# A change to a kernel

A Trainium2 kernel in Tile for eight cores. Each change is traced through the code before it is run; then its result is given, and at the end why.

## The inputs

From the reference program:

~~~python
D_MODEL = 1024
BATCH = 1
SEQ = 256
DEPTH = 2
MEM_LEN = 256
POOL_WIDTH = D_MODEL // 2
POOL_GROUPS = 4
POOL_WINDOWS = (2, 4, 8, 16)
POOL_GROUP_IN = POOL_WIDTH // POOL_GROUPS
POOL_GROUP_OUT = D_MODEL // POOL_GROUPS
CONV_WIDTH = D_MODEL // 2
CONV_KERNEL = 31
IN_COLS = POOL_WIDTH + 2 * CONV_WIDTH + 2 * D_MODEL
N_XHEADS = 4
XHEAD_DIM = D_MODEL // N_XHEADS
D_FF = 2816
N_EXPERTS = 8
TOP_K = 2
N_DENSE = (DEPTH + 1) // 2
N_MOE = DEPTH // 2
EPS = 1e-6
kernel_name = "hybrid_pool_conformer_xattn_moe_trunk"
_drawn_inputs = setup_float32
def setup_float32(seed: int = 0) -> dict:
    key = jax.random.key(0)
    ks = iter(jax.random.split(key, 32))
    f32 = jnp.float32
    def w(shape, fan_in):
        return jax.random.normal(next(ks), shape, f32) * (fan_in ** -0.5)
    def gain(shape):
        return 1.0 + 0.01 * jax.random.normal(next(ks), shape, f32)
    def bias(shape):
        return 0.01 * jax.random.normal(next(ks), shape, f32)
    return {
        "x": jax.random.normal(next(ks), (BATCH, SEQ, D_MODEL), f32),
        "mem": jax.random.normal(next(ks), (BATCH, MEM_LEN, D_MODEL), f32),
        "g_mix": gain((DEPTH, D_MODEL)),
        "w_in": w((DEPTH, D_MODEL, IN_COLS), D_MODEL),
        "w_pool": w((DEPTH, POOL_GROUPS, POOL_GROUP_IN, POOL_GROUP_OUT), POOL_GROUP_IN),
        "pool_scale": 1.0 + 0.02 * jax.random.normal(next(ks), (DEPTH, D_MODEL), f32),
        "w_dw": w((DEPTH, CONV_KERNEL, 1, CONV_WIDTH), CONV_KERNEL),
        "b_dw": bias((DEPTH, CONV_WIDTH)),
        "conv_ln_g": gain((DEPTH, CONV_WIDTH)),
        "conv_ln_b": bias((DEPTH, CONV_WIDTH)),
        "w_conv_out": w((DEPTH, CONV_WIDTH, D_MODEL), CONV_WIDTH),
        "w_mix_out": w((DEPTH, D_MODEL, D_MODEL), D_MODEL),
        "g_xattn": gain((DEPTH, D_MODEL)),
        "g_mem": gain((DEPTH, D_MODEL)),
        "w_xq": w((DEPTH, D_MODEL, D_MODEL), D_MODEL),
        "w_xkv": w((DEPTH, D_MODEL, 2 * D_MODEL), D_MODEL),
        "w_xo": w((DEPTH, D_MODEL, D_MODEL), D_MODEL),
        "g_ffn": gain((DEPTH, D_MODEL)),
        "w_ffn_gu": w((N_DENSE, D_MODEL, 2 * D_FF), D_MODEL),
        "w_ffn_down": w((N_DENSE, D_FF, D_MODEL), D_FF),
        "w_router": w((N_MOE, D_MODEL, N_EXPERTS), D_MODEL),
        "b_router": bias((N_MOE, N_EXPERTS)),
        "w_moe_gu": w((N_MOE, N_EXPERTS, D_MODEL, 2 * D_FF), D_MODEL),
        "w_moe_down": w((N_MOE, N_EXPERTS, D_FF, D_MODEL), D_FF),
        "g_final": gain((D_MODEL,)),
    }
def setup_float32(seed=0):
    import zlib
    import numpy as np
    out = dict(_drawn_inputs(seed))
    spreads = {}
    factors = {'g_mix': 3.067,
     'conv_ln_g': 6.317,
     'conv_ln_b': 4.026,
     'g_xattn': 8.0,
     'g_mem': 8.0,
     'g_final': 185.002,
     'g_ffn': 8.0,
     'b_router': 64.0}
    for name, (base, spread) in spreads.items():
        noise = np.random.default_rng([zlib.crc32(name.encode()), seed]).standard_normal(out[name].shape)
        drawn = base * np.exp(spread * noise) if base else spread * noise
        out[name] = jnp.asarray(drawn.astype(out[name].dtype))
    for name, factor in factors.items():
        out[name] = (out[name] * factor).astype(out[name].dtype)
    return out
def setup_inputs():
    return {k: jnp.asarray(v).astype(jnp.bfloat16) for k, v in setup_float32(0).items()}
~~~

## The kernel

This version passes the check below. Parts that the changes do not touch are left out, as marked.

~~~python
import concourse.bass as bass
import concourse.tile as tile
from concourse import mybir
C8 = ("core_a", "core_b", "hbm")
C4 = ("core_a", "core_b")
BF = mybir.dt.bfloat16
F32 = mybir.dt.float32
FH = mybir.dt.float16
I32 = mybir.dt.int32
ACT = mybir.ActivationFunctionType
ALU = mybir.AluOpType
AX = mybir.AxisListType
GROUPS = [list(range(8))]
EPS = 1e-6
NF = 11
CAP = 128
# ... lines 17 to 37 left out
def kernel(tc, ins, outs):
    nc = tc.nc
    V, S, P, T = nc.vector, nc.scalar, nc.gpsimd, nc.tensor
    dma = nc.sync.dma_start
# ... lines 42 to 44 left out
    half = nc.tensor.partition_id() % 2
    from contextlib import ExitStack
    with ExitStack() as es:
        const = es.enter_context(tc.sbuf_pool(name="const", bufs=1))
        wp = es.enter_context(tc.sbuf_pool(name="wp", bufs=1))
        act = es.enter_context(tc.sbuf_pool(name="act", bufs=1))
        ev2 = es.enter_context(tc.sbuf_pool(name="ev2", bufs=2))
        psp = es.enter_context(tc.psum_pool(name="psp", bufs=6))
        psy = es.enter_context(tc.psum_pool(name="psy", bufs=1))
        def ps(shape, dt=F32):
            n = 1
            for d in shape[1:]:
                n *= d
            t = psp.tile([128, 512 if dt == F32 else 1024], dt, tag="ps", name="ps")
            v = t[0:shape[0], 0:n]
            if len(shape) == 3:
                v = v.rearrange("p (a b) -> p a b", a=shape[1])
# ... lines 62 to 64 left out
        def sb(pool, shape, dt, tag, **kw):
            _n[0] += 1
            if pool is ev2:
                n = 1
                for d in shape[1:]:
                    n *= d
                n *= 4 if dt == F32 else 2
                if n in SHARED:
                    return pool.tile(shape, dt, tag=f"t{n}", bufs=SHARED[n], name=f"{tag}_{_n[0]}")
            return pool.tile(shape, dt, tag=tag, name=f"{tag}_{_n[0]}", **kw)
        queue = []
        def feed(budget, marker=None):
            while queue and budget > 0:
                us, fn = queue.pop(0)
                budget -= us
                d = fn()
                if marker is not None:
                    tc.add_manual_dep(d.ins, marker.ins.name,
                                      mybir.DependencyInfo(mybir.DependencyClass.Sync, mybir.DependencyReason.DATA),
                                      reason="weights behind the exchange")
        def gather(items, budget=0, between=()):
            with tc.collective(replica_groups=GROUPS, shared_outs=[o for o, *_ in items], sems=len(items)) as cc:
                todo = []
# ... lines 88 to 148 stand in the diff
                    W[l][key] = big(shape, "w_in")
                elif key in "kvq":
                    W[l][key] = small(shape, "w_" + key)
                else:
                    W[l][key] = sb(wp, shape, BF, "w_" + key)
            return W[l][key]
        def queue_in(l):
            src = ins["w_in"][l].rearrange("(k p) c -> p k c", p=128)
            for a, b, o in ((128, 192, pid * 64 + 512), (192, 256, pid * 64 + 1024), (256, 384, pid * 128 + 1536),
                            (384, 512, pid * 128 + 2560), (0, 128, grp * 128)):
                later((b - a) / 128 * 1.46, lambda a=a, b=b, o=o: dma(new(l, "in", [128, 8, 512])[:, :, a:b], src[:, :, ds(o, b - a)]))
            later(0.2, lambda: dma(new(l, "pool", [128, 128])[:], ins["w_pool"][l, 0]))
        def queue_kv(l):
            src = ins["w_xkv"][l].rearrange("(k p) c -> p k c", p=128)
            for i, key in enumerate("kv"):
                later(1.56, lambda i=i, key=key: dma(new(l, key, [128, 8, 256])[:], src[:, :, ds(grp * 256 + i * 1024, 256)]))
        def queue_out(l):
            for h in range(2):
                later(0.75, lambda h=h: dma(new(l, "pw", [128, 8, 128])[h * 64:h * 64 + 64],
                                            ins["w_conv_out"][l].rearrange("(k p) c -> p k c", p=64)))
            later(1.46, lambda: dma(new(l, "mix", [128, 8, 128])[:], ins["w_mix_out"][l].rearrange("(k p) c -> p k c", p=128)))
        def queue_qo(l):
            later(1.56, lambda: dma(new(l, "q", [128, 8, 256])[:], ins["w_xq"][l].rearrange("(k p) c -> p k c", p=128)))
            later(1.46, lambda: dma(new(l, "o", [128, 8, 128])[:], ins["w_xo"][l].rearrange("(k p) c -> p k c", p=128)))
        FT = [(0, 128), (128, 128), (256, 96)]
        wgu, wdn = [], []
        def ffn_up(j):
            wgu.append(big([128, 8, 352], "wgu"))
            src = ins["w_ffn_gu"][0].rearrange("(k p) c -> p k c", p=128)
            return dma(wgu[j][:], src[:, :, ds(pid * 352 + j * 2816, 352)])
        def ffn_down(j):
            wdn.append(small([128, 2, 1024], "wdn"))
            if j == 0:
                return dma(wdn[0][:], ins["w_ffn_down"][0, 0:256, :].rearrange("(t p) c -> p t c", p=128))
            return dma(wdn[1][0:96, 0, :], ins["w_ffn_down"][0, 256:352, :])
# ... lines 184 to 189 left out
        def moe_dma(i, part):
            if i not in moe_w:
                moe_w[i] = (big([128, 8, 2, 256], "mgu"), small([128, 2, 1024], "mdn"))
            a, b = moe_w[i]
            c0 = (i % NF) * 256
            if part < 2:
                src = ins["w_moe_gu"][0, 0].rearrange("(k p) c -> p k c", p=128)
                return dma(a[:, :, part, :], src[:, :, part * 2816 + c0:part * 2816 + c0 + 256])
            return dma(b[:], ins["w_moe_down"][0, 0, c0:c0 + 256, :].rearrange("(t p) c -> p t c", p=128))
        def queue_moe(i):
# ... lines 200 to 210 stand in the diff
        queue_ffn()
        ones_f = const.tile([128, 128], F32, name="ones_f")
        P.memset(ones_f[:], 1.0)
        ident_f = const.tile([128, 128], F32, name="ident_f")
        P.affine_select(ident_f[:], ones_f[:], [[-1, 128]], ALU.is_equal, 0.0, base=0, channel_multiplier=1)
        ident = const.tile([128, 128], BF, name="ident")
        P.tensor_copy(ident[:], ident_f[:])
        ident_h = const.tile([128, 128], FH, name="ident_h")
        P.tensor_copy(ident_h[:], ident_f[:])
        tri = const.tile([128, 128], BF, name="tri")
        P.affine_select(tri[:], ones_f[:], [[1, 128]], ALU.is_gt, 0.0, base=0, channel_multiplier=-1)
        mhalf = const.tile([128, 2], F32, name="mhalf")
        P.memset(mhalf[:], -0.5)
        ones = const.tile([128, 128], BF, name="ones")
        P.memset(ones[:], 1.0)
        inv1024 = const.tile([8, 1], F32, name="inv1024")
        P.memset(inv1024[:], 1.0 / 1024.0)
        blk512 = const.tile([128, 2, 64], F32, name="blk512")
        P.memset(blk512[:], 0.0)
        for q in range(2):
            P.memset(blk512[q * 64:q * 64 + 64, q, :], 1.0 / 512.0)
        iota_i = const.tile([128, 256], I32, name="iota_i")
# ... lines 233 to 239 stand in the diff
            V.tensor_copy(vt[i][:], p)
        def col(key, i=0, n=1, p=128):
            part, row = R[key]
            return vt[part][0:p, row + i:row + i + n]
        xT = const.tile([128, 256], F32, name="xT")
# ... lines 245 to 248 left out
        turn(0)
# ... lines 250 to 252 left out
        def pair_tiles(p, shape):
            return [sb(act, [p] + shape, BF, "XP", bufs=4) for h in range(2)]
        def warm(n):
            w = psy.tile([128, 512], F32, name="warm", tag="y0")
            for i in range(n):
                T.matmul(w[:, 0:256], ones[:], warm_x[:], start=True, stop=True)
        def send_x(gcol, pair=True, budget=0, filler=None, between=None):
            if pair:
                xg = [sb(ev2, [128, 256], BF, "xg") for h in range(2)]
                XG = pair_tiles(128, [8, 256])
            else:
                xg = [sb(ev2, [128, 256], FH, "xg")]
                XG = [sb(act, [128, 8, 256], FH, "XP", bufs=4)]
            V.tensor_scalar(xg[0][:], xT[:], gcol, None, op0=ALU.mult)
            sq = sb(ev2, [128, 256], F32, "sq32")
            S.activation(sq[:], xT[:], ACT.Square)
            if pair:
                V.scalar_tensor_tensor(xg[1][:], xT[:], gcol, xg[0][:], op0=ALU.mult, op1=ALU.subtract)
            stp = ps([1, 256])
            T.matmul(stp, ones_f[:, 0:1], sq[:], start=True, stop=True)
            st = sb(ev2, [1, 256], F32, "st")
            V.tensor_copy(st[:], stp)
            ST = sb(ev2, [8, 256], F32, "ST")
            items = [(XG[0][:], xg[0][:], "repeat", AG), (ST[:], st[:], "repeat", "R p f -> S (R p) f")]
            if pair:
                items.append((XG[1][:], xg[1][:], "repeat", AG))
            if filler:
                filler()
            gather(items, budget, [(lambda f=f: f(XG, ST)) for f in between or ()])
            return XG, ST
        def mm_pair(out, w, X, x=lambda X, k: X[:, k, :], hs=(0, 1), ks=range(8)):
            for h in hs:
                for k in ks:
                    T.matmul(out, w(k), x(X[h], k), start=k == 0 and h == 0, stop=k == 7 and h == 1)
        def rsqrt(o, v):
            p, n = v.shape
            V.tensor_scalar(o, v, EPS, None, op0=ALU.add)
            P.tensor_tensor(o, o, mhalf[0:p, 0:n], op=ALU.pow)
        HALVES = [slice(0, 128), slice(128, 256)]
        def rstd_cols(ST, own=False):
            n = 1 if own else 2
            p = ps([128, n])
            for i, s in enumerate(HALVES):
                if own:
                    T.matmul(p, ST[:, s], inv_half[0:8, i:i + 1], start=i == 0, stop=i == 1)
                else:
                    T.matmul(p[:, i:i + 1], ST[:, s], inv1024[0:8, 0:1], start=True, stop=True)
# ... lines 300 to 307 left out
        def rows_bc(dgs):
            o = ps([128, 256])
            T.matmul(o, ones_f[:], dgs[:].rearrange("p t f -> p (t f)"), start=True, stop=True)
            rbc = sb(ev2, [128, 256], F32, "rbc")
# ... lines 312 to 323 stand in the diff
            for k in range(8):
                T.transpose(mp[:, k, :], mn[:, k * 128:(k + 1) * 128], ident_f[0:32, 0:32])
            mt = const.tile([128, 8, 32], F32, name="mt")
            V.tensor_copy(mt[:], mp)
            out = []
            for l in range(2):
                m32 = sb(ev2, [128, 8, 32], F32, "m32")
                V.tensor_tensor(m32[:], mt[:], col("g_mem", l * 8, 8).unsqueeze(2).broadcast_to([128, 8, 32]), op=ALU.mult)
                m = [const.tile([128, 8, 32], FH, name=f"m{l}{h}") for h in range(2)]
                split(m[0][:], m[1][:], m32[:])
                out.append(m)
            return out
        def gather_mem(m, l, budget):
            f = lambda a: a.rearrange("p k t -> p (k t)")
            gather([(MG[l][h][:].rearrange("p r k t -> p r (k t)"), f(m[l][h][:]), "repeat", AG) for h in range(2)], budget)
        KT = [const.tile([128, 2, 2, 256], BF, name=f"KT{l}") for l in range(2)]
        VV = [const.tile([128, 2, 256], FH, name=f"VV{l}") for l in range(2)]
        def keys(l, d):
            p = ps([128, 256])
            mm_pair(p, lambda k: W[l]["k"][:, k, d * 128:(d + 1) * 128], MG[l], lambda X, k: X[:, :, k, :])
            return lambda: split(KT[l][:, d, 0], KT[l][:, d, 1], p)
        def values(l, m):
            p = ps([128, 256])
            for k in range(8):
                T.matmul(p, C["mv"][:, k, m * 128:(m + 1) * 128], W[l]["v"][:, k, :], start=k == 0, stop=k == 7)
            S.copy(VV[l][:, m, :], p)
        diag = []
        C = {}
        def make_diag(l):
            dg = const.tile([128, 16, 128], BF, name=f"diag{l}")
            wd = const.tile([128, 32], F32, name=f"wd{l}")
            V.tensor_scalar(wd[:], col(f"dw{l}", 0, 32), 0.5, None, op0=ALU.mult)
            for q in range(2):
                V.tensor_tensor(dg[:, :, q * 64:q * 64 + 64], id2[:].unsqueeze(1).broadcast_to([128, 16, 64]),
# ... lines 358 to 372 stand in the diff
                V.tensor_scalar(lt[:], dif_f[:], win[:, st:st + 1], None, op0=ALU.is_lt)
# ... lines 374 to 380 stand in the diff
            gcols = lambda j: lambda k: W[l]["in"][:, k, 256 + j * 128:384 + j * 128]
# ... lines 382 to 391 stand in the diff
            if extra:
                extra()
            mm_pair(w["ab"], abw, XG, hs=(1,))
            ab, rtok = w["ab"], w["rtok"]
            rbc = rows_bc(w["dgs"])
            mm_pair(gp[0], gcols(0), XG, hs=(1,))
            a_s = sb(ev2, [64, 256], F32, "a_s")
            b_s = sb(ev2, [64, 256], F32, "b_s")
            V.tensor_tensor(b_s[:], ab[64:128, :], rbc[64:128, :], op=ALU.mult)
            S.activation(b_s[:], b_s[:], ACT.Tanh, scale=0.5)
            V.tensor_tensor(a_s[:], ab[0:64, :], rbc[0:64, :], op=ALU.mult)
# ... lines 403 to 406 left out
            V.scalar_tensor_tensor(u32[:], b_s[:], 1.0, a_s[:], op0=ALU.add, op1=ALU.mult)
            V.tensor_copy(U[0][0:64, 30:286], u32[:])
            S.copy(U[0][64:128, 29:285], u32[:])
# ... lines 410 to 412 left out
            mm_pair(gp[1], gcols(1), XG, hs=(0,))
# ... lines 414 to 417 left out
                             start=h == 0 and j == 0, stop=h == 1 and j == 15)
            gates = [sb(act, [128, 256], F32, f"gate{j}") for j in range(2)]
            V.tensor_tensor(gates[0][:], gp[0], rbc[:], op=ALU.mult)
            S.activation(gates[0][:], gates[0][:], ACT.Tanh, scale=0.5)
# ... lines 422 to 431 stand in the diff
                for t, h, k in ups[a:b]:
                    T.matmul(up[:, t, :], XG[h][:, k, t * 128:(t + 1) * 128], W[l]["in"][:, k, 0:128],
                             start=k == 0 and h == 0, stop=k == 7 and h == 1)
            us = sb(ev2, [128, 2, 2, 128], BF, "us")
            def us_lo(t):
                V.scalar_tensor_tensor(us[:, 1, t, :], up[:, t, :], rtok[:, t:t + 1], us[:, 0, t, :],
# ... lines 438 to 440 left out
            V.tensor_reduce(sr[:], CV[:].rearrange("p r m -> p m r"), axis=AX.X, op=ALU.add)
# ... lines 442 to 444 left out
            V.tensor_tensor(xc[:], CV[:], mu.unsqueeze(1).broadcast_to([128, 8, 16]), op=ALU.subtract)
            up_mm(6, 16)
            xs = sb(ev2, [128, 8, 16], F32, "xs")
            S.activation(xs[:], xc[:], ACT.Square)
            S.mul(us[:, 0, 0, :], up[:, 0, :], rtok[:, 0:1])
            bc = lambda key: col(key, l * 8, 8).unsqueeze(2).broadcast_to([128, 8, 16])
            V.tensor_tensor(xc[:], xc[:], bc("ln_g"), op=ALU.mult)
# ... lines 452 to 458 left out
            S.mul(us[:, 0, 1, :], up[:, 1, :], rtok[:, 1:2])
            rcb = sb(ev2, [16, 2, 64], F32, "rcb")
            V.tensor_copy(rcb[:], rc[:].unsqueeze(2).broadcast_to([16, 2, 64]))
            rs = ps([128, 16])
            T.matmul(rs, rcb[:].rearrange("p a b -> p (a b)"), ident_f[0:16, 0:16], start=True, stop=True)
            V.tensor_tensor(xc[:], xc[:], rs.unsqueeze(1).broadcast_to([128, 8, 16]), op=ALU.mult)
            V.tensor_tensor(xc[:], xc[:], bc("ln_b"), op=ALU.add)
            th = sb(ev2, [128, 8, 16], F32, "th")
            S.activation(th[:], xc[:], ACT.Tanh, scale=0.5)
            us_lo(1)
            v32 = sb(ev2, [128, 128], F32, "v32")
            V.scalar_tensor_tensor(v32[:].rearrange("p (k t) -> p k t", k=8), th[:], 1.0, xc[:], op0=ALU.add, op1=ALU.mult)
# ... lines 471 to 477 stand in the diff
                for t in range(2):
                    T.matmul(pp, us[:, h, t, :], C["band"][:, t, :], start=h == 0 and t == 0, stop=h == 1 and t == 1)
            if l == 1:
                k0 = keys(l, 0)
            pl = sb(ev2, [128, 2, 256], BF, "pl")
            pl32 = sb(ev2, [128, 256], F32, "pl32")
            V.tensor_tensor(pl32[:], pp, C["icnt"][:], op=ALU.mult)
# ... lines 485 to 489 left out
            S.mul(ys[:], yp, ps_scale[:, l:l + 1])
            zp = sb(act, [128, 256], F32, "zp")
            V.scalar_tensor_tensor(zp[:], gates[0][:], 1.0, ys[:], op0=ALU.add, op1=ALU.mult)
            k0()
            VG = [sb(act, [128, 8, 8, 16], BF, f"VG{h}") for h in range(2)]
            yc = [ps([128, 128]) for q in range(2)]
            def pw(h):
# ... lines 497 to 503 stand in the diff
            for q in range(2):
                V.scalar_tensor_tensor(par(z1)[:, q, :], par(gates[1])[:, q, :], 1.0, yc[q], op0=ALU.add, op1=ALU.mult)
            z = [sb(ev2, [128, 256], BF, "z") for h in range(2)]
            V.scalar_tensor_tensor(z[0][:], z1[:], 0.25, zp[:], op0=ALU.mult, op1=ALU.add)
            z32 = sb(ev2, [128, 256], F32, "z32")
            V.scalar_tensor_tensor(z32[:], z1[:], 0.25, zp[:], op0=ALU.mult, op1=ALU.add)
            V.tensor_tensor(z[1][:], z32[:], z[0][:], op=ALU.subtract)
            mv = sb(act, [128, 8, 256], FH, "mv")
            S.copy(mv[:].rearrange("p k (r t) -> p k r t", r=8), MG[l][0][:].rearrange("p r k t -> p k r t"))
            C["mv"] = mv
            k1 = keys(l, 1)
            k1()
# ... lines 516 to 524 stand in the diff
                    mm_pair(w["qp"][d], lambda k: W[l]["q"][:, k, d * 128:(d + 1) * 128], XG,
# ... lines 526 to 540 stand in the diff
            V.tensor_scalar(sm[:, 0:1], rt[:, 0:1], 0.0625, None, op0=ALU.mult)
            qs = sb(ev2, [128, 2, 2, 128], BF, "qs")
            for d in range(2):
                S.copy(qs[:, 0, d, :], qp[d])
                V.tensor_tensor(qs[:, 1, d, :], qp[d], qs[:, 0, d, :], op=ALU.subtract)
            sp = ps([128, 256])
# ... lines 547 to 553 stand in the diff
            S.activation(pe[:], sp, ACT.Exp, bias=sm[:, 2:3], scale=sm[:, 0:1], accum_out=sm[:, 3:4])
            V.reciprocal(sm[:, 3:4], sm[:, 3:4])
            pb = sb(ev2, [128, 256], FH, "pb")
            V.tensor_scalar(pb[:], pe[:], sm[:, 3:4], None, op0=ALU.mult)
# ... lines 558 to 563 left out
            for d in range(2):
                for m in range(2):
                    T.matmul(op[:, d, :], VV[l][:, m, d * 128:(d + 1) * 128], pts[:, m, :], start=m == 0, stop=m == 1)
            os_ = sb(ev2, [128, 2, 128], FH, "os")
# ... lines 568 to 574 stand in the diff
                    i = h * 2 + d
                    T.matmul(xd, W[l]["o"][:, i, :], OG[:, 2 * h:2 * h + 2, d, :], start=i == 0, stop=i == 7)
            V.tensor_tensor(xT[:], xT[:], xd, op=ALU.add)
        def reduce_features(Y, budget=0):
            YR = sb(ev2, [128, 8, 256], Y.dtype, "AG")
            gather([(YR[:], Y[:], "rearrange", "R p S f -> S p R f")], budget)
# ... lines 581 to 583 left out
            V.tensor_tensor(xT[:], xT[:], p, op=ALU.add)
        def ffn():
            w = {}
            def up(XG, t, j):
                f0, fn = FT[t]
                p = ps([fn, 256])
# ... lines 590 to 604 stand in the diff
                if t < 2:
                    nxt = up(XG, t + 1, 0)
                if t == 0:
                    rbc = rows_bc(w["dgs"])
                gs = sb(ev2, [128, 256], F32, "f_g")
                V.tensor_tensor(gs[0:fn], g, rbc[0:fn], op=ALU.mult)
                th = sb(ev2, [128, 256], F32, "f_t")
# ... lines 612 to 619 stand in the diff
                for t, (f0, fn) in enumerate(FT):
                    for f in range(4):
                        T.matmul(py[f], wdn[t // 2][0:fn, t % 2, (f4 + f) * 128:(f4 + f + 1) * 128], hT[0:fn, t, :],
                                 start=t == 0, stop=t == 2)
                for f in range(4):
                    if f % 2:
                        S.mul(Y[:, f4 + f, :], py[f], 32.0)
                    else:
                        V.tensor_scalar(Y[:, f4 + f, :], py[f], 32.0, None, op0=ALU.mult)
            warm(8)
            reduce_features(Y)
        def moe():
            xg = sb(ev2, [128, 256], F32, "xg32")
            V.tensor_scalar(xg[:], xT[:], col("g_ffn", 1), None, op0=ALU.mult)
# ... lines 634 to 636 left out
            S.activation(sq[:], xT[:], ACT.Square)
            wr = sb(act, [128, 8], F32, "wr")
            V.tensor_copy(wr[:], wr_b[:])
            br = sb(act, [128, 8], F32, "br")
            V.tensor_copy(br[:], br_b[:])
# ... lines 642 to 652 left out
            XK = sb(ev2, [128, 8, 2, 128], BF, "XG")
# ... lines 654 to 701 left out
            def selection(s):
# ... lines 703 to 715 left out
                wT = sb(act, [128, 256], BF, "wT")
# ... lines 717 to 721 left out
            def experts(s, weights):
                hg, wT = selection(s)
                yp = [psy.tile([128, 512], F32, name="y", tag=f"y{j}") for j in range(2)]
                for i in range(NF):
                    a, b = weights(i)
                    for f in range(2):
                        g = ps([128, CAP])
                        for k in range(8):
                            T.matmul(g, a[:, k, 0, f * 128:(f + 1) * 128], hg[:, k, :], start=k == 0, stop=k == 7)
                        u = ps([128, CAP])
                        for k in range(8):
                            T.matmul(u, a[:, k, 1, f * 128:(f + 1) * 128], hg[:, k, :], start=k == 0, stop=k == 7)
                        th = sb(ev2, [128, CAP], F32, "m_t")
                        S.activation(th[:], g, ACT.Tanh, scale=0.5)
                        V.scalar_tensor_tensor(th[:], th[:], 1.0, g, op0=ALU.add, op1=ALU.mult)
                        h = sb(ev2, [128, CAP], BF, "m_h")
                        V.tensor_tensor(h[:], th[:], u, op=ALU.mult)
                        for j in range(2):
                            T.matmul(yp[j][:], h[:], b[:, f, j * 512:(j + 1) * 512],
                                     start=i == 0 and f == 0, stop=i == NF - 1 and f == 1)
                y = sb(act, [128, 1024], BF, "ymoe")
                S.mul(y[:, 0:512], yp[0][:], 0.5)
                V.tensor_scalar(y[:, 512:1024], yp[1][:], 0.5, None, op0=ALU.mult)
                return y, wT
            def streamed(base, ahead):
                def weights(i):
                    for n in range(i, min(i + ahead, NF)):
                        if base + n not in moe_w:
                            for part in range(3):
                                moe_dma(base + n, part)
                    return moe_w[base + i]
                return weights
            feed(100)
            cnt = nc.values_load(cnt_i[0:1, 0:1], min_val=0, max_val=256)
            y, wT = experts(0, streamed(0, 7))
            Y = sb(act, [128, 8, 256], BF, "Y")
            for f in range(8):
                p = ps([128, 256])
# ... lines 760 to 766 stand in the diff
                    V.tensor_tensor(Y[:, f, :], Y[:, f, :], p, op=ALU.add)
            reduce_features(Y)
        def final():
            xg = sb(ev2, [128, 256], BF, "xg")
            V.tensor_scalar(xg[:], xT[:], col("g_final"), None, op0=ALU.mult)
            sq = sb(ev2, [128, 256], F32, "sq32")
            S.activation(sq[:], xT[:], ACT.Square)
# ... lines 774 to 784 left out
            XK = sb(ev2, [128, 8, 2, 128], BF, "XG")
            gather([(LS[:], ls[:], "repeat", "R p f -> S p R f"),
                    (XK[:].rearrange("p r t c -> p r (t c)"), xts[:].rearrange("p t c -> p (t c)"), "repeat", "R p f -> S p R f")])
            rt = sb(act, [128, 2], F32, "rt3")
            V.tensor_reduce(rt[:], LS[:].rearrange("p r f -> p f r"), axis=AX.X, op=ALU.add)
            V.tensor_scalar(rt[:], rt[:], 1.0 / 1024, EPS, op0=ALU.mult, op1=ALU.add)
            P.tensor_tensor(rt[:], rt[:], mhalf[:], op=ALU.pow)
            o = sb(act, [128, 2, 8, 128], BF, "Y")
            V.tensor_scalar(o[:, 0], XK[:, :, 0, :], rt[:, 0:1], None, op0=ALU.mult)
            S.mul(o[:, 1], XK[:, :, 1, :], rt[:, 1:2])
            dst = outs[0][0].rearrange("(t p) c -> p t c", p=128)
            for t in range(2):
                dma(dst[:, t, :], o[:, t].rearrange("p r c -> p (r c)"))
        warm_x = const.tile([128, 256], BF, name="warm_x")
        P.memset(warm_x[:], 1.0)
        iota_f = const.tile([128, 256], F32, name="iota_f")
        pid_f = const.tile([128, 1], F32, name="pid_f")
        onehot = const.tile([128, 8], F32, name="onehot")
        inv_half = const.tile([8, 2], F32, name="inv_half")
        win = const.tile([128, 5], F32, name="win")
        ps_scale = const.tile([128, 2], F32, name="ps_scale")
        id2 = const.tile([128, 64], F32, name="id2")
        def constants():
# ... lines 808 to 811 left out
            V.tensor_reduce(win[:, 0:1], win[:, 2:5], axis=AX.X, op=ALU.add)
            V.tensor_scalar(win[:, 0:1], win[:, 0:1], 2.0, None, op0=ALU.add)
            V.tensor_scalar(win[:, 1:2], win[:, 0:1], 128.0, None, op0=ALU.add)
# ... lines 815 to 817 left out
            V.tensor_reduce(inv_half[:], oh, axis=AX.X, op=ALU.add)
            V.tensor_scalar(inv_half[:], inv_half[:], 1.0 / 1024.0, None, op0=ALU.mult)
            V.tensor_tensor(id2[:], ident_f[:, 0:64], ident_f[:, 64:128], op=ALU.add)
            turn(1)
# ... lines 822 to 845 stand in the diff
~~~

## The check

Each version is built for the chip and then run in the instruction-level simulator with its race detector on. The run must end, and the outputs must be finite and agree with the reference within bounds. A version can fail by a data race, a semaphore race, a deadlock, NaN or inf, wrong values, a read of memory that it has not written, or a refusal by the build. The simulator fills memory that was never written with NaN and refuses most reads of bytes that still belong to an earlier tile. Tile gives a tile its slot at its first write; tiles of one tag take their slots in the order in which the code first writes them, while other ready work may be reordered; a deadlock over slots is found when the kernel is built.

## Change 1, to the kernel above

~~~diff
--- before.py
+++ after.py
@@ -88,61 +88,66 @@
                 for (o, i, mode, pat), sem in zip(items, cc.sems):
                     inc = cc.remote_dma_broadcast_einops(o, i, remote_sem=sem, **{mode: pat})
                     todo.append((sem, inc, o))
-                trig = cc.last_trigger
+                feed(budget, cc.last_trigger)
                 for i, (sem, inc, o) in enumerate(todo):
                     cc.wait_inc(sem, inc, acquire=[o])
                     if i < len(between):
                         between[i]()
-            feed(budget, trig)
         AG = "R p f -> S p R f"
         one = const.tile([128, 1], F32, name="one")
         V.memset(one[:], 0.0)
         S.activation(one[:], one[:], ACT.Tanh)
-        vecs = [const.tile([128, 128], BF, name=f"vec{i}") for i in range(2)]
+        vecs = [const.tile([128, 128], BF, name=f"vec{i}") for i in range(3)]
         R = {}
-        rows = [0, 0]
+        rows = [0, 0, 0]
         def vrow(part, key, ap, n, w=128, eng=None):
             row = rows[part]
             o = vecs[part][row:row + n, 0:w]
             if w == 64:
                 o = vecs[part][row:row + n, :].rearrange("p (s c) -> p s c", s=2)
                 ap = ap.unsqueeze(1).broadcast_to([n, 2, 64])
-            (eng or nc.scalar.dma_start)(o, ap)
+            (eng or dma)(o, ap)
             R[key] = (part, row)
             rows[part] += n
         xtok = const.tile([128, 2, 128], BF, name="xtok")
         dma(xtok[:], ins["x"][0].rearrange("(t p) c -> p t c", p=128))
         for v in vecs:
             V.memset(v[:], 0.0)
-        vrow(0, "g_mix", ins["g_mix"][:, :], 2)
-        vrow(0, "g_mem", ins["g_mem"][:, :].rearrange("l (k c) -> (l k) c", c=128), 16, eng=dma)
+        vrow(0, "g_mem", ins["g_mem"][:, :].rearrange("l (k c) -> (l k) c", c=128), 16, eng=nc.scalar.dma_start)
         memt = const.tile([32, 1024], BF, name="memt")
         nc.scalar.dma_start(memt[:], ins["mem"][0])
+        vrow(0, "g_mix", ins["g_mix"][:, :], 2)
         pid_i = const.tile([128, 1], I32, name="pid_i")
         dma(pid_i[:], nc.partition_id_tensor[0:1, 0:1].bitcast(I32).broadcast_to([128, 1]))
-        for l in range(2):
-            R[f"dw{l}"] = (1, rows[1])
-            row = rows[1]
-            v = vecs[1]
-            nc.scalar.dma_start(v[row:row + 15, :], ins["w_dw"][l, 0:30, 0, :].rearrange("(j s) c -> j (s c)", s=2))
-            nc.scalar.dma_start(v[row + 15:row + 16, 0:64], ins["w_dw"][l, 30:31, 0, :])
-            nc.scalar.dma_start(v[row + 16:row + 17, 64:128], ins["w_dw"][l, 0:1, 0, :])
-            nc.scalar.dma_start(v[row + 17:row + 32, :], ins["w_dw"][l, 1:31, 0, :].rearrange("(j s) c -> j (s c)", s=2))
-            rows[1] += 32
-        vrow(1, "g_xattn", ins["g_xattn"][:, :], 2)
-        vrow(1, "g_ffn", ins["g_ffn"][:, :], 2)
-        vrow(1, "g_final", ins["g_final"][:].rearrange("(a c) -> a c", a=1), 1)
-        vrow(1, "pool_scale", ins["pool_scale"][:, :], 2)
-        vrow(1, "b_dw", ins["b_dw"][:, :], 2, 64)
-        vrow(1, "ln_g", ins["conv_ln_g"][:, :].rearrange("l (k c) -> (l k) c", c=64), 16, 64)
-        vrow(1, "ln_b", ins["conv_ln_b"][:, :].rearrange("l (k c) -> (l k) c", c=64), 16, 64)
+        def taps(l, part):
+            row = rows[part]
+            R[f"dw{l}"] = (part, row)
+            v = vecs[part]
+            dma(v[row:row + 15, :], ins["w_dw"][l, 0:30, 0, :].rearrange("(j s) c -> j (s c)", s=2))
+            dma(v[row + 15:row + 16, 0:64], ins["w_dw"][l, 30:31, 0, :])
+            dma(v[row + 16:row + 17, 64:128], ins["w_dw"][l, 0:1, 0, :])
+            dma(v[row + 17:row + 32, :], ins["w_dw"][l, 1:31, 0, :].rearrange("(j s) c -> j (s c)", s=2))
+            rows[part] += 32
+        def vectors():
+            taps(0, 1)
+            vrow(1, "b_dw", ins["b_dw"][:, :], 2, 64)
+            vrow(1, "ln_g", ins["conv_ln_g"][:, :].rearrange("l (k c) -> (l k) c", c=64), 16, 64)
+            vrow(1, "ln_b", ins["conv_ln_b"][:, :].rearrange("l (k c) -> (l k) c", c=64), 16, 64)
+            vrow(1, "pool_scale", ins["pool_scale"][:, :], 2)
+            vrow(1, "g_xattn", ins["g_xattn"][:, :], 2)
+        def vectors_late():
+            taps(1, 2)
+            vrow(2, "g_ffn", ins["g_ffn"][:, :], 2)
+            vrow(2, "g_final", ins["g_final"][:].rearrange("(a c) -> a c", a=1), 1)
+            dma(wr_b[:], ins["w_router"][0])
+            dma(br_b[:], ins["b_router"][0:1, :].broadcast_to([128, 8]))
         W = [{}, {}]
         def later(us, fn):
             queue.append((us, fn))
         def big(shape, name):
             return wp.tile(shape, BF, tag="mgu", bufs=7, name=name)
         def small(shape, name):
-            return wp.tile(shape, BF, tag="mdn", bufs=8, name=name)
+            return wp.tile(shape, BF, tag="mdn", bufs=7, name=name)
         def new(l, key, shape):
             if key not in W[l]:
                 if key == "in":
@@ -200,11 +205,10 @@
             for part in range(3):
                 later(1.6, lambda part=part: moe_dma(i, part))
         wr_b = const.tile([128, 8], BF, name="wr_b")
-        nc.scalar.dma_start(wr_b[:], ins["w_router"][0])
         br_b = const.tile([128, 8], BF, name="br_b")
-        nc.scalar.dma_start(br_b[:], ins["b_router"][0:1, :].broadcast_to([128, 8]))
         queue_in(0)
-        feed(100)
+        feed(1.4)
+        vectors()
         queue_kv(0)
         queue_out(0)
         queue_qo(0)
@@ -233,7 +237,7 @@
         P.iota(iota_i[:], [[1, 256]], base=0, channel_multiplier=0)
         dif_i = const.tile([128, 256], I32, name="dif_i")
         P.iota(dif_i[:], [[1, 256]], base=0, channel_multiplier=-1)
-        vt = [const.tile([128, 128], F32, name=f"vt{i}") for i in range(2)]
+        vt = [const.tile([128, 128], F32, name=f"vt{i}") for i in range(3)]
         def turn(i):
             p = ps([128, 128], BF)
             T.transpose(p, vecs[i][:], ident[:])
@@ -312,12 +316,14 @@
             V.tensor_copy(rbc[:], o)
             return rbc
         MG = [[const.tile([128, 8, 8, 32], FH, name=f"MG{l}{h}") for h in range(2)] for l in range(2)]
-        def prep_mem():
+        def stat_mem():
             msq = sb(act, [32, 1024], F32, "Y")
             mss = const.tile([32, 2], F32, name="mss")
             S.activation(msq[:], memt[:], ACT.Square, accum_out=mss[:, 0:1])
             V.tensor_scalar(mss[:, 1:2], mss[:, 0:1], 1.0 / 1024, EPS, op0=ALU.mult, op1=ALU.add)
             P.tensor_tensor(mss[:, 1:2], mss[:, 1:2], mhalf[0:32, 0:1], op=ALU.pow)
+            return mss
+        def prep_mem(mss):
             mn = sb(ev2, [32, 1024], F32, "mn")
             V.tensor_scalar(mn[:], memt[:], mss[:, 1:2], None, op0=ALU.mult)
             mp = ps([128, 8, 32])
@@ -358,15 +364,16 @@
                                 wd[:, q * 16:q * 16 + 16].unsqueeze(2).broadcast_to([128, 16, 64]), op=ALU.mult)
             diag.append(dg)
         def make_band():
-            dif_f = sb(ev2, [128, 256], F32, "dif_f")
+            dif_f = const.tile([128, 256], F32, name="dif_f")
             V.tensor_copy(dif_f[:], dif_i[:])
-            cnt = sb(ev2, [128, 256], F32, "cnt")
+            cnt = const.tile([128, 256], F32, name="cnt")
             V.tensor_scalar(cnt[:], iota_f[:], 1.0, win[:, 0:1], op0=ALU.add, op1=ALU.min)
             icnt = const.tile([128, 256], F32, name="icnt")
             V.reciprocal(icnt[:, 0:16], cnt[:, 0:16])
             V.tensor_copy(icnt[:, 16:256], icnt[:, 15:16].broadcast_to([128, 240]))
             band = const.tile([128, 2, 256], BF, name="band")
-            for st in range(2):
+            C["icnt"], C["band"] = icnt, band
+            def half(st):
                 lt = sb(ev2, [128, 256], F32, "lt")
                 eq = sb(ev2, [128, 256], F32, "eq")
                 o = 128.0 * st
@@ -374,7 +381,8 @@
                 V.scalar_tensor_tensor(lt[:], dif_f[:], o, lt[:], op0=ALU.is_ge, op1=ALU.mult)
                 V.scalar_tensor_tensor(eq[:], dif_f[:], o, cnt[:], op0=ALU.is_equal, op1=ALU.mult)
                 V.tensor_tensor(band[:, st, :], lt[:], eq[:], op=ALU.subtract)
-            C["icnt"], C["band"] = icnt, band
+            half(0)
+            C["half"] = half
         def mixer(l, budget, filler=None, extra=None):
             w = {}
             gp = {}
@@ -382,10 +390,11 @@
             abw = lambda k: W[l]["in"][:, k, 128:256]
             def on_hi(XG, ST):
                 w["ab"] = ps([128, 256])
-                mm_pair(w["ab"], abw, XG, hs=(0,))
+                mm_pair(w["ab"], abw, XG, hs=(0,), ks=range(4))
             def on_st(XG, ST):
                 w["rtok"] = rstd_cols(ST)
                 w["dgs"] = rows_diag(w["rtok"])
+                mm_pair(w["ab"], abw, XG, hs=(0,), ks=range(4, 8))
                 gp[0] = ps([128, 256])
                 mm_pair(gp[0], gcols(0), XG, hs=(0,))
             XG, ST = send_x(col("g_mix", l), budget=budget, filler=filler or (lambda: warm(10)), between=[on_hi, on_st])
@@ -422,10 +431,12 @@
             cs = sb(ev2, [128, 128], F32, "cs")
             V.tensor_scalar(cs[:], cp, col("b_dw", l), None, op0=ALU.add)
             CV = sb(ev2, [128, 8, 16], F32, "CV")
-            gather([(CV[:], cs[:].rearrange("p (s f) -> p s f", s=8), "rearrange", "R p S f -> S p R f")], 7)
+            gather([(CV[:], cs[:].rearrange("p (s f) -> p s f", s=8), "rearrange", "R p S f -> S p R f")], 6.2 if l == 0 else 4.8)
             mm_pair(gp[1], gcols(1), XG, hs=(1,))
             V.tensor_tensor(gates[1][:], gp[1], rbc[:], op=ALU.mult)
             S.activation(gates[1][:], gates[1][:], ACT.Tanh, scale=0.5)
+            if l == 0:
+                make_band()
             up = ps([128, 2, 128])
             ups = [(t, h, k) for t in range(2) for h in range(2) for k in range(8)]
             def up_mm(a, b):
@@ -471,7 +482,7 @@
             vs = [sb(ev2, [128, 128], BF, f"vs{h}") for h in range(2)]
             split(vs[0][:], vs[1][:], v32[:])
             if l == 0:
-                make_band()
+                C["half"](1)
                 k0 = keys(l, 0)
             pp = ps([128, 256])
             for h in range(2):
@@ -497,7 +508,7 @@
                 for q in range(2):
                     p = slice(q * 64, q * 64 + 64)
                     mm_pair(yc[q], lambda k: W[l]["pw"][p, k, :], VG, lambda X, k: X[p, :, k, :], hs=(h,))
-            gather([(VG[h][:].rearrange("p r k t -> p r (k t)"), vs[h][:], "repeat", AG) for h in range(2)], 2,
+            gather([(VG[h][:].rearrange("p r k t -> p r (k t)"), vs[h][:], "repeat", AG) for h in range(2)], 3 if l == 0 else 0,
                    [lambda: pw(0), lambda: pw(1)])
             z1 = sb(ev2, [128, 256], F32, "z1")
             par = lambda a: a[:].rearrange("p (m s) -> p s m", s=2)
@@ -516,9 +527,9 @@
             ZG = pair_tiles(128, [8, 256])
             xd = ps([128, 256])
             mix = lambda h: mm_pair(xd, lambda k: W[l]["mix"][:, k, :], ZG, hs=(h,))
-            gather([(ZG[h][:], z[h][:], "repeat", AG) for h in range(2)], 2, [lambda: mix(0), lambda: mix(1)])
+            gather([(ZG[h][:], z[h][:], "repeat", AG) for h in range(2)], 3 if l == 0 else 0, [lambda: mix(0), lambda: mix(1)])
             V.tensor_tensor(xT[:], xT[:], xd, op=ALU.add)
-        def attention(l, extra=None):
+        def attention(l, extra=None, after=None):
             w = {}
             def q_mm(XG, h):
                 for d in range(2):
@@ -526,15 +537,16 @@
                             lambda X, k: X[:, k, ds(half * 128, 128)], hs=(h,))
             def on_hi(XG, ST):
                 w["qp"] = [ps([128, 128]) for d in range(2)]
-                q_mm(XG, 0)
             def on_st(XG, ST):
                 w["rt"] = rstd_cols(ST, own=True)
+                q_mm(XG, 0)
             def filler():
                 values(l, 0)
-                values(l, 1)
                 if extra:
                     extra()
-            XG, ST = send_x(col("g_xattn", l), budget=6, filler=filler, between=[on_hi, on_st])
+            XG, ST = send_x(col("g_xattn", l), budget=3 if l == 0 else 4.8, filler=filler, between=[on_hi, on_st])
+            if after:
+                after()
             q_mm(XG, 1)
             qp, rt = w["qp"], w["rt"]
             sm = sb(ev2, [128, 4], F32, "sm")
@@ -547,7 +559,8 @@
             todo = [(d, a, b) for a, b in ((0, 0), (0, 1), (1, 0)) for d in range(2)]
             for i, (d, a, b) in enumerate(todo):
                 T.matmul(sp, qs[:, a, d, :], KT[l][:, d, b, :], start=i == 0, stop=i == 5)
-            warm(8)
+            values(l, 1)
+            warm(2)
             V.tensor_reduce(sm[:, 1:2], sp, axis=AX.X, op=ALU.max)
             V.tensor_scalar(sm[:, 2:3], sm[:, 1:2], sm[:, 0:1], -1.0, op0=ALU.mult, op1=ALU.mult)
             pe = sb(ev2, [128, 256], F32, "pe")
@@ -568,7 +581,7 @@
             V.tensor_copy(os_[:], op)
             warm(8)
             OG = sb(ev2, [128, 8, 2, 128], FH, "AG")
-            gather([(OG[:].rearrange("p r d t -> p r (d t)"), os_[:].rearrange("p d t -> p (d t)"), "repeat", AG)], 1.5)
+            gather([(OG[:].rearrange("p r d t -> p r (d t)"), os_[:].rearrange("p d t -> p (d t)"), "repeat", AG)], 1.5 if l == 0 else 0)
             xd = ps([128, 256])
             for h in range(4):
                 for d in range(2):
@@ -590,15 +603,17 @@
                 for k in range(8):
                     T.matmul(p, wgu[j][:, k, f0:f0 + fn], XG[0][:, k, :], start=k == 0, stop=k == 7)
                 return p
-            def on_hi(XG, ST):
-                w["g"] = up(XG, 0, 0)
             def on_st(XG, ST):
                 w["rtok"] = rstd_cols(ST)
                 w["dgs"] = rows_diag(w["rtok"])
-            XG, ST = send_x(col("g_ffn", 0), pair=False, budget=8, filler=lambda: warm(10), between=[on_hi, on_st])
+                w["g"] = up(XG, 0, 0)
+            XG, ST = send_x(col("g_ffn", 0), pair=False, budget=8, filler=lambda: warm(8), between=[lambda *a: None, on_st])
             hT = sb(act, [128, 3, 256], FH, "hT")
             rbc = None
             nxt = None
+            fin = []
+            def close(t, fn, th, us):
+                V.scalar_tensor_tensor(hT[0:fn, t, :], th[0:fn], 1.0, us[0:fn], op0=ALU.add, op1=ALU.mult)
             for t, (f0, fn) in enumerate(FT):
                 g = w["g"] if t == 0 else nxt
                 u = up(XG, t, 1)
@@ -612,8 +627,11 @@
                 S.activation(th[0:fn], gs[0:fn], ACT.Tanh, scale=0.5)
                 us = sb(ev2, [128, 256], F32, "f_u")
                 V.scalar_tensor_tensor(us[0:fn], u, 1 / 64.0, rbc[0:fn], op0=ALU.mult, op1=ALU.mult)
-                V.scalar_tensor_tensor(th[0:fn], th[0:fn], 1.0, gs[0:fn], op0=ALU.add, op1=ALU.mult)
-                V.tensor_tensor(hT[0:fn, t, :], th[0:fn], us[0:fn], op=ALU.mult)
+                P.tensor_tensor(us[0:fn], us[0:fn], gs[0:fn], op=ALU.mult)
+                fin.append((t, fn, th, us))
+                if t:
+                    close(*fin[t - 1])
+            close(*fin[2])
             Y = sb(act, [128, 8, 256], FH, "Y")
             for f4 in (0, 4):
                 py = [ps([128, 256]) for f in range(4)]
@@ -760,7 +778,7 @@
                 T.matmul(p, y[:, f * 128:(f + 1) * 128], wT[:], start=True, stop=True)
                 (S.copy if f % 2 else V.tensor_copy)(Y[:, f, :], p)
             with tc.If(cnt > CAP):
-                y, wT = experts(1, streamed(NF, 6))
+                y, wT = experts(1, streamed(NF, 5))
                 for f in range(8):
                     p = ps([128, 256])
                     T.matmul(p, y[:, f * 128:(f + 1) * 128], wT[:], start=True, stop=True)
@@ -822,24 +840,29 @@
             V.tensor_scalar(ps_scale[:], col("pool_scale", 0, 2), 0.5, None, op0=ALU.mult)
         mem_parts = []
         def start():
-            mem_parts.append(prep_mem())
+            warm(10)
+            mem_parts.append(prep_mem(mss))
             constants()
             make_diag(0)
+        def late_constants():
+            turn(2)
+            make_diag(1)
         def spread_mem():
             gather_mem(mem_parts[0], 0, 0)
-            gather_mem(mem_parts[0], 1, 6.2)
         ET = mybir.EngineType
         with tc.manual_schedule(engines={ET.PE, ET.DVE, ET.Activation}):
-            mixer(0, 0, start, spread_mem)
+            mss = stat_mem()
+            mixer(0, 4.3, start, spread_mem)
             queue_in(1)
-            attention(0, lambda: make_diag(1))
+            vectors_late()
+            attention(0, late_constants, lambda: gather_mem(mem_parts[0], 1, 0))
             queue_kv(1)
             queue_out(1)
             queue_qo(1)
             ffn()
             for i in range(7):
                 queue_moe(i)
-            mixer(1, 5)
+            mixer(1, 3)
             attention(1)
         moe()
         final()
~~~

### Trace

1. Hunks in order.
   - `gather`: `feed` moves ahead of the `wait_inc` loop, marker unchanged.
   - Vectors: a third `vecs` tile, rows repacked, loads mostly on the sync queue, split into `vectors()` and `vectors_late()`; `mdn` goes from 8 to 7 bufs.
   - The router loads move. The first `feed(100)` becomes `feed(1.4)`.
   - `vt` has 3 tiles. `prep_mem` is split.
   - `make_band`: `dif_f` and `cnt` go to const, the halves are split, and the calls move.
   - `mixer`: `ab` matmuls split over k, budgets changed.
   - `attention`: matmuls delayed, `values(l, 1)` later, an `after` hook.
   - `ffn`: first `up` delayed, products on GpSimd, `close` one trip late.
   - `streamed(NF, 5)`, and a new driver order.

2. Vector rows. Part 0 holds `g_mem` at rows 0-15 and `g_mix` at 16-17. Part 1 holds 32+2+16+16+2+2 = 70 rows. Part 2 holds 32+2+1 = 35. All fit 128, and `for v in vecs: V.memset(v[:], 0.0)` covers the rest before `turn` transposes the whole tile. `col` looks keys up in `R`, so row order is free. `dw1`, `g_ffn` and `g_final` live in part 2: `vectors_late()` runs before `attention(0, late_constants, ...)`, whose filler runs `turn(2)` and then `make_diag(1)`. `g_ffn` is first read in `ffn()`, later. `g_xattn`, `b_dw`, `ln_g`, `ln_b`, `pool_scale` and `dw0` are in part 1, turned inside `constants()` in the filler of mixer 0, before `make_diag(0)`. `wr_b` and `br_b` exist when `vectors_late` runs and are read only in `moe()`.

3. Are the weights issued before their readers? A missing key would fail the build, and a missing column slice would read unwritten bytes. `feed(1.4)`: 1.4-0.73 = 0.67, then -0.06, so columns 128-256 are loaded.
   - Mixer 0, `feed(4.3)`: 2.84, 1.38, -0.08, so 256-384, 384-512 and 0-128 are loaded. This now stands before `between`, so `on_st`'s `gcols(0)` follows its DMA in code order. Had `feed` stayed after the loop, that read would have come first.
   - CV, 6.2: pool leaves 6.0, k 4.44, v 2.88, the two `pw` halves 2.13 and 1.38, mix -0.08. All come before `keys(0, 0)`, `pw` and `mix`.
   - VG, 3: q leaves 1.44, o -0.02. Both are present before attention 0.

4. Layer 1. The costs in `queue_ffn` are left out; by size the four loads are near 6.4 in total. Budgets after VG are 3 (ZG), 3, 1.5 and 8, at least 15.5 before `mixer(1, 3)`; the FFN plus `queue_in(1)` need about 12.4. The FFN weights lead the queue and the 8 is spent before `on_st` calls `up`. `kv` and `out` of layer 1 raise the need to about 18.5; mixer 1 adds 3, and its CV gather 4.8, before `keys(1, 0)` and `pw`. That is 23.3 plus overshoots. `q` and `o` bring the need to about 21.5, also met at CV. No budget is lost to an empty queue: 7.5 is spent before `queue_kv(1)` while about 12.4 is queued.

5. Can early feeding deadlock over weight slots? `mdn` order is k0, v0, q0, wdn0, wdn1, k1, v1 (seven), then q1 on k0's slot, moe0 on q0's, moe1 on v0's, moe2 on wdn0's. Every displaced tile's readers were emitted in layer 0. Budget before `moe()` reaches about moe2. `feed(100)` then brings moe3 to moe6 onto wdn1, k1, q1, v1, all finished. `mgu`: in0, wgu0, wgu1, in1, moe0-2 fill seven; moe3-6 displace them after both mixers. The single-buffer tags `w_pw`, `w_mix` and `w_o` are queued for layer 1 only after `attention(0)`, so their old readers precede.

6. Streaming with 7 `mdn` slots: at i=0 tiles 0-6 exist; at i=1 tile 7 takes tile 0's slot, whose matmuls have been emitted; at i=4 tile 10 takes tile 3's. The last trips allocate nothing. The second pass asks for 11-15 at i=0, displacing 4-8, then one per trip. No circular wait appears.

7. Band. `dif_f`, `cnt`, `icnt` and `band` are const. The inner function `half` shadows the partition parity only inside `make_band`, which does not use the parity; `attention` still sees the outer one. `win` and `iota_f` were set in `constants()`. `C["half"](1)` writes `band[:, 1]` before `pp`'s matmuls, and `half(0)` runs earlier.

8. `ab` split: start is at `k == 0 and h == 0` and stop at k=7, h=1. The matmuls of `rstd_cols` between use another PSUM tile, hence another bank, so their `first_mm` clearing, which the Trainium skill's PSUM page limits to the addressed bank and quadrants, leaves `ab` intact. The ffn's empty first `between` still follows a `wait_inc`, and `up` follows both.

9. Attention. `qp` is first written after the `rstd_cols` tile, in code order. `values(l, 1)` writes `VV[l][:, 1]` after the scores and before the `op` loop reads m=1. PSUM live there: `qp` two, `sp`, `p`, within six. `gather_mem(..., 1, 0)` sits before anything reads `MG[1]`, which first happens in mixer 1. The `mem_parts` tiles are const.

10. FFN tail. Product: us = (u/64·rbc)·gs, then hT = (th+1)·us, equal to the former product. `P.tensor_tensor` takes only SBUF operands, as the Trainium skill's GPSIMD page requires; `u` in PSUM is still read by VectorE. `close` covers 0 at t=1, 1 at t=2, and 2 after the loop. Does the delay starve the ev2 slots? Each trip adds `gs`, `th`, `us` of 1024 bytes; at t=1 the tiles `rbc`, `th0`, `us0`, `gs1`, `th1`, `us1` are wanted together, six (gs0 is free once its GpSimd product ends). With separate tags of 2 bufs it fits. With a shared `t1024`, five slots would lock, because `us1` is written ahead of `close(0)` on VectorE. The `SHARED` table is left out. The former `make_band` needed `us`, `dif_f`, `cnt`, `lt`, `eq`, so at least five if shared; six is not shown, and this stays the open point.

11. Space: `mdn` drops 4096 bytes per partition; added are 256 + 512 + 1024 + 1024 = 2816. The total falls.

12. `mss = stat_mem()` precedes the mixer, and `start` reads it later. `warm_x` is memset before `warm(10)`. A DMA emitted inside the collective block is new; no printed line forbids it, and the marker dependency on the trigger is unchanged.

13. Weighing: no printed line shows a read ahead of its write or a slot cycle. The riskiest new access is the gate matmul on a partly loaded `in` tile, closed by `feed(budget, cc.last_trigger)` ahead of the waits together with the 4.3 count. The remaining doubt is the unseen slot count for the delayed `close`. The forecast is a pass, with a deadlock as the alternative.

Verdict before the run: it passes the check (chance of passing: 79 in 100).

### Result

The version passed the check.

## Why change 1 passed

A near version read memory that it had not written, or went out of bounds:

~~~text
concourse.bass_interp.WorkerFailure: Worker process crashed during simulation: 1 (exit code 1), 2 (exit code 1), 3 (exit code 1), 4 (exit code 1), 5 (exit code 1), 6 (exit code 1), 7 (exit code 1), 8 (exit code 1)
Worker 1 raised RuntimeError: Attempt to read data for sbuf tensor w_in_135 (id: 15) accessed memory that's uninitialized
(The other workers' errors are in this exception's `raised`, and on stderr.)
~~~

From that version to this one:

~~~diff
--- before.py
+++ after.py
@@ -89,10 +89,9 @@
                     inc = cc.remote_dma_broadcast_einops(o, i, remote_sem=sem, **{mode: pat})
                     todo.append((sem, inc, o))
-                trig = cc.last_trigger
+                feed(budget, cc.last_trigger)
                 for i, (sem, inc, o) in enumerate(todo):
                     cc.wait_inc(sem, inc, acquire=[o])
                     if i < len(between):
                         between[i]()
-            feed(budget, trig)
         AG = "R p f -> S p R f"
         one = const.tile([128, 1], F32, name="one")
~~~

The place most likely to break is layer 0's first gate matmul. `feed(1.4)` loads only columns 128 to 256 of the `in` tile (0.73 each, leaving 0.67, then -0.06). Columns 256 to 384, which `gcols(0)` reads inside `on_st`, come from the mixer's own `budget` of 4.3.

The rule comes from the code: `feed` pops a queued lambda and only then issues its DMA, so a load orders a read only if it is emitted before that read. Here `feed(budget, cc.last_trigger)` stands ahead of the `wait_inc` loop that calls `between[i]()`, so the DMAs for 256 to 384, 384 to 512 and 0 to 128 (2.84, 1.38, -0.08) precede `mm_pair(gp[0], gcols(0), XG, hs=(0,))`.

In the near version `feed(budget, trig)` stood after the loop, so `on_st` emitted that matmul while nothing had written those columns. Its message names `w_in_135` as uninitialized, the tile made by `big(shape, "w_in")`. The message names no instruction; the `gcols(0)` read in layer 0 is the only one that the printed code leaves, since the `ab` columns 128 to 256 were already issued and the remaining columns are read only after `send_x` returns. In the kernel before the change, `feed(100)` after `queue_in(0)` loaded the whole tile first, which protected the late `feed`.

On a chip. No chip run of this version is shown, and a pass in the simulator leaves that open.

The trace in hindsight. The forecast was right. Step 3 decided it, saying that with the old place of `feed` "that read would have come first", which is the near version's failure. Its budget sums recount correctly: 2.84, 1.38, -0.08 and 6.0, 4.44, 2.88, 2.13, 1.38, -0.08. Step 10's doubt whether six live tiles get slots rested on the left-out `SHARED` table; the build's success settles that no slot deadlock arises there. Step 4 rested on the left-out costs in `queue_ffn`; the pass settles that every layer 1 load was issued in time. Step 12's doubt about DMAs emitted inside the collective block is settled for the builder and simulator.

To carry over. When weight loads are popped from a budgeted queue and the up-front budget is cut, sum the budget up to each matmul, by column slice, and check that the feeding call is emitted before any callback that reads the slice.
